# A change to a kernel

A Trainium2 kernel in Tile for eight cores. Each change is traced through the code before it is run; then its result is given, and at the end why.

## The inputs

From the reference program:

~~~python
D_MODEL = 1024
BATCH = 1
SEQ = 512
DEPTH = 2
MIX_WIDTH = D_MODEL
DIFF_HEADS = 4
DIFF_QK_DIM = 64
DIFF_V_DIM = 2 * DIFF_QK_DIM
A_QK = DIFF_HEADS * 2 * DIFF_QK_DIM
A_WIDTH = DIFF_HEADS * DIFF_V_DIM
Q_BLOCK = 128
B_WIDTH = MIX_WIDTH - A_WIDTH
CONV_GROUPS = 8
CONV_WIDTH = 3
EVEN_IN = 2 * A_QK + A_WIDTH + 3 * B_WIDTH
EVEN_SPLITS = (A_QK, 2 * A_QK, 2 * A_QK + A_WIDTH,
               2 * A_QK + A_WIDTH + B_WIDTH, 2 * A_QK + A_WIDTH + 2 * B_WIDTH)
CHUNK = 128
SGU_WIDTH = MIX_WIDTH
SGU_GROUPS = 8
SGU_GROUP_DIM = SGU_WIDTH // SGU_GROUPS
ODD_IN = 2 * SGU_WIDTH
REL_BUCKETS = 32
REL_MAX_DIST = 128
FFN_HIDDEN = -(-8 * D_MODEL // (3 * 256)) * 256
N_EVEN = (DEPTH + 1) // 2
N_ODD = DEPTH // 2
RMS_EPS = 1e-6
kernel_name = "hybrid_diffattn_shortconv_sgu_block"
_first_inputs = setup_float32
_narrow_inputs = setup_float32
~~~

The reference program's inputs, by name, type and shape, before any split over the cores:

~~~text
x: bfloat16 [1, 512, 1024]
rel_bias: bfloat16 [32, 4]
w_in_even: bfloat16 [1, 1024, 3072]
diff_lambda: bfloat16 [1, 4, 64]
diff_subln_g: bfloat16 [1, 128]
conv_w: bfloat16 [1, 3, 512]
w_out_even: bfloat16 [1, 1024, 1024]
w_in_odd: bfloat16 [1, 1024, 2048]
sgu_ln_g: bfloat16 [1, 1024]
sgu_ln_b: bfloat16 [1, 1024]
sgu_w: bfloat16 [1, 8, 128, 128]
sgu_b: bfloat16 [1, 8, 128]
w_out_odd: bfloat16 [1, 1024, 1024]
norm_g: bfloat16 [2, 4, 1024]
w_gate: bfloat16 [2, 1024, 2816]
w_up: bfloat16 [2, 1024, 2816]
w_down: bfloat16 [2, 2816, 1024]
~~~

## The kernel

This version passes the check below. Parts that the changes do not touch are left out, as marked.

~~~python
import numpy as np
import ml_dtypes
import concourse.bass as bass
from concourse import mybir
BF = mybir.dt.bfloat16
F32 = mybir.dt.float32
ACT = mybir.ActivationFunctionType
ALU = mybir.AluOpType
AX = mybir.AxisListType
GROUPS = [list(range(8))]
ALL = ("core_a", "core_b", "hbm")
NEG = -1e30
def input_shard_spec():
    return {
        "rel_bias": (None, ("core_a", "core_b")),
        "conv_w": (None, None, ALL),
        "w_gate": (None, None, ALL),
        "w_up": (None, None, ALL),
        "w_down": (None, ALL, None),
        "w_out_odd": (None, ALL, None),
        "sgu_w": (None, ALL, None, None),
        "sgu_ln_g": (None, ALL),
# ... lines 23 to 25 left out
def _bucket(n):
    n = np.maximum(n, 0)
    nf = np.maximum(n, 1).astype(np.float32)
    large = 16 + (np.log(nf / np.float32(16)) / np.float32(np.log(8.0)) * np.float32(16)).astype(np.int32)
    return np.where(n < 16, n, np.minimum(large, 31))
C_ID, C_C, C_SE, C_SO, C_R, C_E4, C_TR, C_J = 0, 128, 256, 384, 512, 544, 672, 800
C_N = 928
# ... lines 33 to 63 left out
class Planner:
    HOP = 170
    def __init__(self):
        self.free = dict.fromkeys("PVAGS", 0)
        self.ev, self.waiting = {}, {}
        self.runnable, self.seq = [], 0
        self.end, self.eng = 0, None
        self.dma = 1000
        self.anchors = []
        self.filler, self.fill = None, 0.4
        self.banks = {"f": [(0, b) for b in (0, 1, 2, 3)], "a": [(0, b) for b in (4, 5)], "s": [(0, b) for b in (6, 7)]}
        self.bankq = {k: [] for k in self.banks}
        self.kind = {b: k for k, v in self.banks.items() for _, b in v}
    def spawn(self, gen, prio, ready=None):
        t = {"gen": gen, "prio": prio, "lb": self.end if ready is None else ready, "last": (0, None)}
        if ready is None:
            t["last"] = (self.end, self.eng)
        self.step(t, None)
# ... lines 82 to 104 left out
    def take(self, t, kind):
        self.banks[kind].sort()
        when, b = self.banks[kind].pop(0)
        t["lb"] = max(t["lb"], when)
        return b
    def put(self, b):
        k = self.kind[b]
        self.banks[k].append((self.end + 100, b))
        if self.bankq[k]:
            w = self.bankq[k].pop(0)
            self.step(w, self.take(w, k))
    def at(self, name, when=None):
        self.ev[name] = self.end + self.HOP if when is None else when
        for w in self.waiting.pop(name, []):
            w["lb"] = max(w["lb"], self.ev[name])
            self.step(w, None)
    def anchor(self, inst):
        self.anchors.append((self.end, inst))
    def moved(self, nbytes, delay, tail):
        self.dma = max(self.dma, self.end + delay) + nbytes / 360
        return self.dma + tail
    def begin(self, t, e):
        when, last = t["last"]
        return max(t["lb"], when + (20 if e == last else self.HOP), self.free[e])
    def choose(self):
        best = None
        for t, seq in self.runnable:
            _, start, e, dur = min((self.begin(t, e) + d, self.begin(t, e), e, d) for e, d in t["req"])
            key = (start, t["prio"], seq)
            if best is None or key < best[0]:
                best = (key, t, seq, e, dur)
        return best
    def run(self):
        while self.runnable:
            key, t, seq, e, dur = self.choose()
            self.runnable.remove((t, seq))
            if e == "P" and self.filler is not None:
                gap = key[0] - self.free["P"]
                if gap > 300:
                    self.filler(int(gap * self.fill / 230))
            self.start, self.eng = key[0], e
            self.end = self.start + dur
            self.free[e] = self.end
            t["last"], t["lb"] = (self.end, e), self.end
            self.note(t, e, dur)
            self.step(t, None)
        assert not self.waiting and not any(self.bankq.values()), (list(self.waiting), self.bankq)
    def note(self, t, e, dur):
        pass
def kernel(tc, ins, outs):
    nc = tc.nc
    V, S, G, PE, SP = nc.vector, nc.scalar, nc.gpsimd, nc.tensor, nc.sync
    out = outs[0]
    cst_np, oh_np, gs_np, pc_np = _constants()
    cst_d = nc.inline_tensor(cst_np, name="cst")
# ... lines 160 to 162 left out
    toep_d = nc.dram_tensor("toep", [1, 512], BF)
# ... lines 164 to 171 left out
    ):
        D = Planner()
        LAT = 950
        pid = SP.partition_id()
        count = [0]
        def ptile(b, shape, dt=F32):
            count[0] += 1
            return pp.tile(shape, dt, name=f"ps{count[0]}", offset=2048 * b)
        xt = [wp.tile([128, 1024], BF, name=f"xt{T}") for T in range(4)]
        cst = wp.tile([128, C_N], BF, name="cst_s")
        oh = wp.tile([33, 512], BF, name="oh")
        w_a = wp.tile([128, 8, 448], BF, name="w_a")
        tab = wp.tile([64, 1], BF, name="tab")
        V.memset(tab[:], NEG)
        warm = wp.tile([1, 2], F32, name="warm")
        V.memset(warm[:], 0.0)
        S.activation(warm[:, 1:2], warm[:, 0:1], ACT.Exp)
        zeros = wp.tile([128, 512], BF, name="zeros")
        V.memset(zeros[:], 0.0)
        def load_x(T):
            SP.dma_start(out=xt[T][:], in_=x_in[T * 128:(T + 1) * 128, :])
            D.at(f"x{T}", D.moved(262144, 1000, LAT))
        def load_wa(j):
            if j == 2:
                SP.dma_start(out=w_a[:, :, 128:256], in_=we[:, :, bass.ds((pid // 2) * 128 + 1024, 128)])
            else:
                c = (0, 64, 128, 256, 320, 384)[j]
                SP.dma_start(out=w_a[:, :, c:c + 64], in_=we[:, :, bass.ds(pid * 64 + 512 * j, 64)])
            D.at(f"wa{j}", D.moved(262144 * (2 if j == 2 else 1), 1000, LAT))
        SP.dma_start(out=tab[:32, :], in_=ins["rel_bias"][:, :])
        SP.dma_start(out=oh[:], in_=oh_d[:, :])
        D.moved(36000, 0, 0)
        load_x(0)
        SP.dma_start(out=cst[:, 0:128], in_=cst_d[:, 0:128])
        D.at("cst", D.moved(65536, 1000, LAT))
        load_wa(0)
        load_wa(1)
        gn = wp.tile([8, 128], BF, name="gn")
        G.dma_start(out=gn[:], in_=ins["norm_g"][0, 0, :].rearrange("(kt p) -> kt p", p=128))
        gsum = wp.tile([128, 256], F32, name="gsum_s")
        G.dma_start(out=gsum[:], in_=gs_d[:, :])
        cw = wp.tile([64, 3], BF, name="cw")
        G.dma_start(out=cw[:], in_=ins["conv_w"][0].rearrange("j c -> c j"))
        dl = wp.tile([128, 256], BF, name="dl")
        G.dma_start(out=dl[:], in_=ins["diff_lambda"][0].rearrange("a d -> (a d)").unsqueeze(0).broadcast_to([128, 256]))
        pcc = wp.tile([128, 34], BF, name="pcc")
        rows = wp.tile([1, 4, 128], BF, name="rows")
        pg = wp.tile([4, 8, 256], BF, name="pg")
        G.dma_start(out=pg[:], in_=ins["norm_g"].rearrange("l n (g c) -> g (l n) c", g=4))
        D.moved(400000, 0, 0)
        neghalf = wp.tile([128, 1], F32, name="neghalf")
        V.memset(neghalf[:], -0.5)
        ones_row = wp.tile([1, 128], BF, name="ones_row")
        V.memset(ones_row[:], 1.0)
        ident = cst[:, C_ID:C_ID + 128]
        identf = gsum[:, 128:256]
        w_oe = wp.tile([128, 8, 1024], BF, name="w_oe")
        w_oo = wp.tile([128, 1024], BF, name="w_oo")
        w_io = wp.tile([128, 8, 256], BF, name="w_io")
        sgw = wp.tile([128, 128], BF, name="sgw")
        w_g, w_u, w_d, w_dt = [], [], [], []
        for l in range(2):
            w_g.append(wp.tile([128, 8, 384], BF, name=f"wg{l}"))
            w_u.append(wp.tile([128, 8, 384], BF, name=f"wu{l}"))
            w_d.append(wp.tile([128, 2, 1024], BF, name=f"wd{l}"))
            w_dt.append(wp.tile([128, 1024], BF, name=f"wdt{l}"))
# ... lines 238 to 240 left out
        def weight_loads():
            yield "x1", 262144, xt[1][:], x_in[128:256, :]
            yield "wa2", 524288, w_a[:, :, 128:256], we[:, :, bass.ds((pid // 2) * 128 + 1024, 128)]
            yield "cst2", 205000, cst[:, 128:], cst_d[:, 128:]
            for j in (3, 4, 5):
                c = (0, 64, 128, 256, 320, 384)[j]
                yield f"wa{j}", 262144, w_a[:, :, c:c + 64], we[:, :, bass.ds(pid * 64 + 512 * j, 64)]
            yield "pcc", 20000, pcc[:], pc_d[bass.ds(pid, 1), :, :].rearrange("a p c -> (a p) c")
            yield "x2", 262144, xt[2][:], x_in[256:384, :]
            wo = ins["w_out_even"][0].rearrange("(kt p) c -> p kt c", p=128)
            for k in (4, 5):
                yield f"oe{k}", 262144, w_oe[:, k, :], wo[:, k, :]
            yield "x3", 262144, xt[3][:], x_in[384:512, :]
            for k in (6, 7, 0, 1, 2, 3):
                yield f"oe{k}", 262144, w_oe[:, k, :], wo[:, k, :]
            for l in range(2):
                for nm, w, src in (("g", w_g[l], "w_gate"), ("u", w_u[l], "w_up")):
                    wv = ins[src][l].rearrange("(kt p) c -> p kt c", p=128)
                    for k in (0, 4):
                        yield f"{nm}{l}{k}", 360448, w[:, k:k + 4, 0:352], wv[:, k:k + 4, :]
                for m in range(2):
                    yield f"d{l}{m}", 262144, w_d[l][:, m, :], ins["w_down"][l][m * 128:(m + 1) * 128, :]
                yield f"d{l}2", 196608, w_dt[l][0:96, :], ins["w_down"][l][256:352, :]
                if l == 0:
                    for u in (1, 0):
                        for k in (0, 4):
                            yield (f"io{u}{k}", 262144, w_io[:, k:k + 4, u * 128:(u + 1) * 128],
                                   wodd[:, k:k + 4, bass.ds(pid * 128 + 1024 * u, 128)])
                    yield "sgw", 65536, sgw[:], ins["sgu_w"][0, 0]
                    yield "oo", 262144, w_oo[:], ins["w_out_odd"][0]
        def loader():
            for name, nbytes, dst, src in weight_loads():
                while True:
                    yield "S", 400
                    if D.dma < D.end + 1600:
                        break
                dma = SP.dma_start(out=dst, in_=src)
                past = [i for e, i in D.anchors if e <= D.start]
                if past:
                    tc.add_manual_dep(dma.ins, past[-1].ins.name,
                                      mybir.DependencyInfo(mybir.DependencyClass.Sync, mybir.DependencyReason.DATA),
                                      reason="keeps the load from queueing ahead of the exchanges")
                D.at(name, D.moved(nbytes, 1000, LAT))
        def eps_rsqrt(o, ms, eps):
            me = wk.tile([128, 1], F32, name="me", tag="me", bufs=6)
            yield "V", 100
            V.tensor_scalar(out=me[:], in0=ms, scalar1=eps, scalar2=None, op0=ALU.add)
            yield "G", 560
            G.tensor_tensor(out=o[:], in0=me[:], in1=neghalf[:], op=ALU.pow)
        Q = range(4)
        a1 = [sp.tile([128, 192], BF, name=f"a1_{q}") for q in Q]
        hT = [[sp.tile([128, 8, 8, 16], BF, name=f"hT{n}_{q}") for q in Q] for n in range(3)]
        ff = [[sp.tile([128, 1024], BF, name=f"f{l}_{q}") for q in Q] for l in range(3)]
        stt = [sp.tile([128, 8, 6], F32, name=f"stt_{q}") for q in Q]
        fo = [sp.tile([128, 8, 256], BF, name=f"fo_{q}") for q in Q]
        shared = [b[:] for L in (a1, *hT, *ff, stt, fo) for b in L]
        with tc.collective(replica_groups=GROUPS, shared_outs=shared, sems=36) as cc, tc.manual_schedule():
            semi = iter(cc.sems)
            def send(ev, dst, src, nbytes, **pat):
                yield "G", 90
                sem = next(semi)
                inc = cc.remote_dma_broadcast_einops(dst, src, remote_sem=sem, **pat)
                cc.wait_inc(sem, inc, acquire=[dst])
                D.at(ev, D.moved(nbytes, 500, 500))
            toe = wp.tile([1, 512], BF, name="toe")
            bias = wp.tile([128, 512], BF, name="bias")
            gT = wp.tile([128, 8], F32, name="gT")
            lprod = wk.tile([128, 128], F32, name="lprod", tag="mx")
            lsum = wp.tile([128, 2], F32, name="lsum")
            lex = wp.tile([128, 2], F32, name="lex")
            lam = wp.tile([128, 1], F32, name="lam")
            coef = wp.tile([128, 1], F32, name="coef")
            pcf = wp.tile([128, 2], F32, name="pcf")
            dgw = wp.tile([64, 3, 64], BF, name="dgw")
            cwf = wp.tile([64, 3], F32, name="cwf")
            qT = wp.tile([64, 512], BF, name="qT")
            kT = wp.tile([64, 512], BF, name="kT")
            zT = wp.tile([64, 516], BF, name="zT")
            vv = wp.tile([128, 4, 128], BF, name="vv")
            bg = wp.tile([128, 4, 64], F32, name="bg")
            s1 = [sp.tile([128, 192], BF, name=f"s1_{q}") for q in Q]
            xo = [sp.tile([128, 256], F32, name=f"xo_{q}") for q in Q]
            pgb = wp.tile([128, 8, 256], BF, name="pgb")
            gsub = wp.tile([128, 128], F32, name="gsub")
            wsT = wp.tile([128, 128], BF, name="wsT")
            eln = wp.tile([128, 128], F32, name="eln")
            gcol = wp.tile([128, 1], F32, name="gcol")
            def gain0():
                b = yield "bank", "s"
                yield "ev", "cst"
                yield "P", 30
                gp = ptile(b, [128, 8], BF)
                PE.transpose(gp[:], gn[:], cst[0:8, C_ID:C_ID + 8])
                yield "V", 100
                V.tensor_copy(gT[:], gp[:])
                D.put(b)
                D.at("gT")
            def rel_bias():
                b = yield "bank", "s"
                yield "P", 430
                tp = ptile(b, [128, 512])
                PE.matmul(tp[:], lhsT=tab[0:33, 0:1].broadcast_to([33, 128]), rhs=oh[:], start=True, stop=True)
                yield "A", 480
                S.copy(toe[:], tp[0:1, :])
                yield "S", 400
                SP.dma_start(out=toep_d[:, :], in_=toe[:])
                stored = D.moved(0, 1000, LAT)
                yield "V", 250
                V.tensor_copy(bias[:, 0:256], tp[:, 0:1].broadcast_to([128, 256]))
                D.put(b)
                D.at("toep", stored)
                yield "ev", "toep"
                yield "S", 400
                SP.dma_start(out=bias[:, 256:512], in_=bass.AP(toep_d, 0, [[1, 128], [1, 256]]))
                D.at("bias", D.moved(70000, 1000, LAT))
            def lam_coef():
                yield "V", 300
                V.memset(zT[:, 0:4], 0.0)
                for j in range(2):
                    V.scalar_tensor_tensor(out=lprod[:, j * 64:(j + 1) * 64], in0=dl[:, j * 128:j * 128 + 64], scalar=1.0,
                                           in1=dl[:, j * 128 + 64:j * 128 + 128], op0=ALU.mult, op1=ALU.mult,
                                           accum_out=lsum[:, j:j + 1])
                yield "A", 150
                S.activation(lex[:], lsum[:], ACT.Exp)
                yield "ev", "pcc"
                yield "V", 600
                V.scalar_tensor_tensor(out=lam[:], in0=lex[:, 0:1], scalar=0.8 - 0.6, in1=lex[:, 1:2], op0=ALU.add, op1=ALU.subtract)
                V.tensor_copy(pcf[:], pcc[:, 32:34])
                V.tensor_scalar(out=coef[:], in0=lam[:], scalar1=pcf[:, 1:2], scalar2=pcf[:, 0:1], op0=ALU.mult, op1=ALU.add)
                V.tensor_copy(cwf[:], cw[:])
                for j in range(3):
                    V.tensor_scalar(out=dgw[:, j, :], in0=cst[0:64, C_ID:C_ID + 64], scalar1=cwf[:, j:j + 1], scalar2=None, op0=ALU.mult)
                D.at("coef")
                for i, (nm) in enumerate(("diff_subln_g", "sgu_ln_g", "sgu_ln_b")):
                    yield "G", 520
                    G.dma_start(out=rows[:, i, :], in_=ins[nm][:, :])
                    D.moved(3000, 0, 0)
                yield "G", 520
                G.dma_start(out=rows[:, 3, :], in_=ins["sgu_b"][0])
                D.at("rows", D.end + 2500)
                yield "ev", "rows"
                b = yield "bank", "s"
                yield "P", 60
                rp = ptile(b, [128, 128])
                PE.matmul(rp[:], lhsT=ones_row[:], rhs=rows[:, 0, :], start=True, stop=True)
                yield "V", 200
                V.tensor_scalar(out=gsub[:], in0=rp[:], scalar1=0.8, scalar2=None, op0=ALU.mult)
                D.put(b)
                D.at("gsub")
            def gains(j):
                b = yield "bank", "s"
                yield "P", 300
                gp = ptile(b, [128, 512])
                PE.matmul(gp[:], lhsT=cst[0:4, C_E4:C_E4 + 128], rhs=pg[:, 2 * j:2 * j + 2, :].rearrange("g n c -> g (n c)"),
                          start=True, stop=True)
                yield "AV", 490, 610
                (S.copy if D.eng == "A" else V.tensor_copy)(pgb[:, 2 * j:2 * j + 2, :].rearrange("p n c -> p (n c)"), gp[:])
                D.put(b)
                D.at(f"pg{j}")
            def norm0(T, rs, rb):
                junk = wk.tile([128, 1024], BF, name="junk0", tag="fs", bufs=3)
                ss = wk.tile([128, 1], F32, name="ss0", tag="ss0", bufs=4)
                yield "ev", f"x{T}"
                yield "A", 1000
                S.activation(junk[:], xt[T][:], ACT.Square, scale=1.0 / 32, accum_out=ss[:])
                yield from eps_rsqrt(rs, ss[:], 1e-6)
                D.at(f"rs{T}")
                b = yield "bank", "s"
                yield "P", 430
                rp = ptile(b, [128, 128])
                PE.matmul(rp[:], lhsT=rs[:, 0:1].broadcast_to([128, 128]), rhs=identf, start=True, stop=True)
                yield "AV", 190, 210
                (S.copy if D.eng == "A" else V.tensor_copy)(rb[:], rp[:])
                D.put(b)
                D.at(f"rb{T}")
            def stage_in(T, pr):
                hx = wk.tile([128, 8, 128], BF, name="hx", tag="hx")
                rs = wk.tile([128, 1], F32, name="rs0", tag="rs0", bufs=4)
                rb = wk.tile([128, 128], F32, name="rb", tag="rb")
                D.spawn(norm0(T, rs, rb), pr - .5, 0)
                yield "ev", f"x{T}"
                yield "ev", "cst"
                b = yield "bank", "f"
                b2 = yield "bank", "f"
                tp = [ptile(b, [128, 5, 128], BF), ptile(b2, [128, 3, 128], BF)]
                for k in range(8):
                    if k in (0, 5):
                        yield "P", 330 if k == 0 else 200
                    PE.transpose(tp[k // 5][:, k % 5, :], xt[T][:, k * 128:(k + 1) * 128], ident)
                yield "ev", "gT"
                def part(v):
                    if v:
                        yield "V", 740
                        D.anchor(V.tensor_tensor(out=hx[:, 0:5, :], in0=tp[0][:],
                                                 in1=gT[:, 0:5].unsqueeze(2).broadcast_to([128, 5, 128]), op=ALU.mult))
                    else:
                        for k in range(5, 8):
                            yield "A", 250
                            S.mul(hx[:, k, :], tp[1][:, k - 5, :], gT[:, k:k + 1])
                    D.put(b if v else b2)
                    D.at(f"hx{T}{v}")
                D.spawn(part(0), pr)
                D.spawn(part(1), pr)
                yield "ev", f"hx{T}0"
                yield "ev", f"hx{T}1"
                D.spawn(proj_qk(T, hx, rb), pr)
                D.spawn(proj_vb(T, hx, rs), pr)
                D.spawn(proj_ch(T, hx, rb), pr)
                D.spawn(own_x(T), pr + 1)
            def proj_qk(T, hx, rb):
                c = slice(T * 128, T * 128 + 128)
                yield "ev", "wa0"
                yield "ev", "wa1"
                b = yield "bank", "f"
                pq = ptile(b, [128, 128])
                for k in range(8):
                    if k % 4 == 0:
                        yield "P", 250
                    PE.matmul(pq[:], lhsT=w_a[:, k, 0:128], rhs=hx[:, k, :], start=k == 0, stop=k == 7)
                yield "ev", f"rb{T}"
                yield "V", 200
                V.scalar_tensor_tensor(out=qT[:, c], in0=pq[0:64, :], scalar=0.125, in1=rb[0:64, :], op0=ALU.mult, op1=ALU.mult)
                yield "V", 200
                V.tensor_tensor(out=kT[:, c], in0=pq[64:128, :], in1=rb[64:128, :], op=ALU.mult)
                D.put(b)
                D.at(f"qk{T}")
            def proj_vb(T, hx, rs):
                yield "ev", "wa2"
                yield "ev", "wa3"
                b = yield "bank", "f"
                pv = ptile(b, [128, 192])
                for k in range(8):
                    if k % 4 == 0:
                        yield "P", 360
                    PE.matmul(pv[:], lhsT=hx[:, k, :], rhs=w_a[:, k, 128:320], start=k == 0, stop=k == 7)
                yield "ev", f"rs{T}"
                yield "V", 200
                V.tensor_scalar(out=vv[:, T, :], in0=pv[:, 0:128], scalar1=rs[:], scalar2=None, op0=ALU.mult)
                yield "A", 200
                S.mul(bg[:, T, :], pv[:, 128:192], rs[:])
                D.put(b)
                D.at(f"vb{T}")
            def proj_ch(T, hx, rb):
                yield "ev", "wa4"
                yield "ev", "wa5"
                b = yield "bank", "f"
                pc = ptile(b, [128, 128])
                for k in range(8):
                    if k % 4 == 0:
                        yield "P", 250
                    PE.matmul(pc[:], lhsT=w_a[:, k, 320:448], rhs=hx[:, k, :], start=k == 0, stop=k == 7)
                yield "ev", f"rb{T}"
                hcs = wk.tile([64, 2, 128], F32, name="hcs", tag="xg")
                yield "V", 200
                V.tensor_tensor(out=hcs[:, 0], in0=pc[64:128, :], in1=rb[64:128, :], op=ALU.mult)
                yield "V", 200
                V.tensor_tensor(out=hcs[:, 1], in0=pc[0:64, :], in1=rb[0:64, :], op=ALU.mult)
                D.put(b)
                yield "G", 450
                G.tensor_tensor(out=zT[:, 4 + T * 128:132 + T * 128], in0=hcs[:, 0], in1=hcs[:, 1], op=ALU.mult)
                D.at(f"z{T}")
            def own_x(T):
                yield "ev", "pcc"
                b = yield "bank", "s"
                yield "P", 150
                xp = ptile(b, [128, 256])
                for g in range(4):
                    PE.matmul(xp[32 * g:32 * g + 32, :], lhsT=pcc[:, 0:32], rhs=xt[T][:, g * 256:(g + 1) * 256],
                              start=True, stop=True, tile_position=(0, 32 * g))
                yield "AV", 290, 340
                (S.copy if D.eng == "A" else V.tensor_copy)(xo[T][:], xp[:])
                D.put(b)
                D.at(f"xo{T}")
            def conv(T):
                yield "ev", f"z{T}"
                yield "ev", f"vb{T}"
                yield "ev", "coef"
                b = yield "bank", "s"
                yield "P", 150
                pcv = ptile(b, [128, 64])
                for j in range(3):
                    o = 2 + T * 128 + j
                    PE.matmul(pcv[:], lhsT=zT[:, o:o + 128], rhs=dgw[:, j, :], start=j == 0, stop=j == 2)
                yield "V", 140
                V.tensor_tensor(out=s1[T][:, 128:192], in0=pcv[:], in1=bg[:, T, :], op=ALU.mult)
                D.put(b)
                D.at(f"cv{T}")
            def attn(T, pr):
                nk = (T + 1) * 128
                D.spawn(conv(T), pr)
                yield "ev", f"qk{T}"
                yield "ev", "bias"
                yield "ev", "cst2"
                b = yield "bank", "f"
                yield "P", nk * .95
                lg = ptile(b, [128, 512])
                PE.matmul(lg[:, :nk], lhsT=qT[:, T * 128:(T + 1) * 128], rhs=kT[:, :nk], start=True, stop=False)
                PE.matmul(lg[:, :nk], lhsT=cst[:, C_J:C_J + 128], rhs=bias[:, 512 - nk:], start=False, stop=True)
                nm = wk.tile([128, 1], F32, name="nm", tag="nm")
                yield "V", 70 + 1.05 * nk
                D.anchor(V.reduce_max(nm[:], lg[:, :nk], axis=AX.X, negate=True))
                p = wk.tile([128, 512], BF, name="p", tag="p")
                sm = wk.tile([128, 1], F32, name="sm", tag="smx")
                yield "A", 240 + .83 * nk
                S.activation(p[:, :nk], lg[:, :nk], ACT.Exp, bias=nm[:], accum_out=sm[:])
                D.put(b)
                rc = wk.tile([128, 1], F32, name="rc", tag="rc")
                b = yield "bank", "f"
                yield "P", nk * .5
                pt_ps = ptile(b, [128, 4, 128], BF)
                for i in range(T + 1):
                    PE.transpose(pt_ps[:, i, :], p[:, i * 128:(i + 1) * 128], ident)
                pt = wk.tile([128, 4, 128], BF, name="pt", tag="pt")
                yield "V", 80 + .55 * nk
                V.tensor_copy(pt[:, :T + 1, :], pt_ps[:, :T + 1, :])
                D.put(b)
                yield "V", 100
                V.reciprocal(rc[:], sm[:])
                yield "ev", f"vb{T}"
                yield "ev", "coef"
                b = yield "bank", "s"
                yield "P", nk * .5
                po = ptile(b, [128, 128])
                for i in range(T + 1):
                    PE.matmul(po[:], lhsT=pt[:, i, :], rhs=vv[:, i, :], start=i == 0, stop=i == T)
                yield "V", 200
                V.tensor_scalar(out=s1[T][:, 0:128], in0=po[:], scalar1=rc[:], scalar2=coef[:], op0=ALU.mult, op1=ALU.mult)
                D.put(b)
                yield "ev", f"cv{T}"
                yield from send(f"a1{T}", a1[T][:], s1[T][:], 393216 // 8, rearrange="R (S i) n -> S (R i) n")
            def rstd(src, tag, then=None):
                junk = wk.tile([128, 256], BF, name="jk", tag="jk", bufs=1)
                ss = wk.tile([128, 1], F32, name="ss", tag="ss", bufs=6)
# ... lines 574 to 576 left out
                if then is not None:
                    then()
                b = yield "bank", "s"
                yield "P", 200
                tot = ptile(b, [128, 1])
                PE.matmul(tot[:], lhsT=gsum[:, 0:128], rhs=ss[:], start=True, stop=True)
                rs = wk.tile([128, 1], F32, name="rs", tag="rs", bufs=6)
                me = wk.tile([128, 1], F32, name="me", tag="me", bufs=6)
                yield "V", 100
                V.tensor_scalar(out=me[:], in0=tot[:], scalar1=1e-6, scalar2=None, op0=ALU.add)
                D.put(b)
                yield "G", 560
                G.tensor_tensor(out=rs[:], in0=me[:], in1=neghalf[:], op=ALU.pow)
                return rs
            def own_tail(b, mix, post, pre, q, tag, pr):
                mg = wk.tile([128, 256], F32, name="mg", tag="mg", bufs=3)
                yield "ev", f"pg{post // 2}"
                def gain():
                    yield "V", 350
                    V.tensor_tensor(out=mg[:], in0=mix[:], in1=pgb[:, post, :], op=ALU.mult)
                    D.at(tag + "mg")
                rs = yield from rstd(mix[:], tag + "sq", lambda: D.spawn(gain(), pr))
                yield "ev", tag + "mg"
                D.put(b)
                if pre is None:
                    ob = wk.tile([128, 256], BF, name="ob", tag="ob")
                    yield "V", 340
                    V.scalar_tensor_tensor(out=ob[:], in0=mg[:], scalar=rs[:], in1=xo[q][:], op0=ALU.mult, op1=ALU.add)
                    yield from send(f"fo{q}", fo[q][:], ob[:], 524288, repeat="R p c -> S p R c")
                    yield "ev", f"fo{q}"
                    for g in range(4):
                        yield "SA"[g % 2 if q == 3 else 0], 400
                        eng = S if q == 3 and g % 2 else SP
                        eng.dma_start(out=out[0, q * 128:(q + 1) * 128, g * 256:(g + 1) * 256].rearrange("(r i) c -> i r c", r=8),
                                      in_=fo[q][32 * g:32 * g + 16, :, :])
                    return
                yield "V", 340
                D.anchor(V.scalar_tensor_tensor(out=xo[q][:], in0=mg[:], scalar=rs[:], in1=xo[q][:], op0=ALU.mult, op1=ALU.add))
                rs = yield from rstd(xo[q][:], tag + "sq2")
                yield "ev", f"pg{pre // 2}"
                hn = wk.tile([128, 256], BF, name="hn", tag="hn", bufs=3)
                yield "V", 340
                D.anchor(V.scalar_tensor_tensor(out=hn[:], in0=xo[q][:], scalar=rs[:], in1=pgb[:, pre, :], op0=ALU.mult, op1=ALU.mult))
                b = yield "bank", "s"
                yield "P", 130
                tp = ptile(b, [128, 2, 128], BF)
                for j in range(2):
                    PE.transpose(tp[:, j, :], hn[:, j * 128:(j + 1) * 128], ident)
                ho = wk.tile([128, 8, 16], BF, name="ho", tag="ho", bufs=4)
                yield "AV", 210, 190
                (S.copy if D.eng == "A" else V.tensor_copy)(ho[:].rearrange("p (g j) m -> p j g m", j=2), tp[:].rearrange("p j (g m) -> p j g m", g=4)[:, :, :, 0:16])
                D.put(b)
                n = pre // 2 - 1
                yield from send(f"h{n}{q}", hT[n][q][:], ho[:], 262144, repeat="R p k m -> S p R k m")
            def own_attn(q, pr):
                yield "ev", f"a1{q}"
                b = yield "bank", "a"
                yield "P", 250
                o2 = ptile(b, [128, 256])
                PE.matmul(o2[:, 0:128], lhsT=cst[:, C_C:C_C + 128], rhs=a1[q][:, 0:128], start=True, stop=True)
                for par, c in ((0, C_SE), (1, C_SO)):
                    PE.matmul(o2[64 * par:64 * par + 64, 128:256], lhsT=a1[q][:, 128:192], rhs=cst[:, c:c + 128],
                              start=True, stop=True, tile_position=(0, 64 * par))
                cT = wk.tile([128, 4, 32], BF, name="cT", tag="cT")
                junk = wk.tile([128, 128], BF, name="jo", tag="jo", bufs=1)
                ss = wk.tile([128, 1], F32, name="sso", tag="sso")
                yield "A", 270
                S.activation(junk[:], o2[:, 0:128], ACT.Square, scale=float(128 ** -0.5), accum_out=ss[:])
                def conv_rows():
                    yield "AV", 170, 200
                    (S.copy if D.eng == "A" else V.tensor_copy)(cT[:].rearrange("p r i -> p (r i)"), o2[:, 128:256])
                    D.at(f"cT{q}")
                D.spawn(conv_rows(), pr)
                rs = wk.tile([128, 1], F32, name="rso", tag="rso")
                yield from eps_rsqrt(rs, ss[:], 1e-5)
                an = wk.tile([128, 128], BF, name="an", tag="an")
                yield "ev", "gsub"
                yield "V", 210
                V.scalar_tensor_tensor(out=an[:], in0=o2[:, 0:128], scalar=rs[:], in1=gsub[:], op0=ALU.mult, op1=ALU.mult)
                yield "ev", f"cT{q}"
                D.put(b)
                b = yield "bank", "s"
                yield "P", 70
                at = ptile(b, [128, 128], BF)
                PE.transpose(at[:], an[:], ident)
                aT = wk.tile([128, 4, 32], BF, name="aT", tag="aT")
                yield "AV", 170, 140
                (S.copy if D.eng == "A" else V.tensor_copy)(aT[:].rearrange("p h i -> p (h i)"), at[:])
                D.put(b)
                for k in range(8):
                    yield "ev", f"oe{k}"
                yield "ev", f"xo{q}"
                b = yield "bank", "a"
                mix = ptile(b, [128, 256])
                for k in (4, 5, 6, 7, 0, 1, 2, 3):
                    if k % 2 == 0:
                        yield "P", 250
                    src = aT if k < 4 else cT
                    for g in range(4):
                        PE.matmul(mix[32 * g:32 * g + 32, :], lhsT=src[:, k % 4, :], rhs=w_oe[:, k, g * 256:(g + 1) * 256],
                                  start=k == 4, stop=k == 3, tile_position=(0, 32 * g))
                yield from own_tail(b, mix, 1, 2, q, f"oa{q}", pr)
            def own_sum(l, post, pre, q, pr):
                yield "ev", f"f{l}{q}"
                b = yield "bank", "a"
                yield "P", 150
                mix = ptile(b, [128, 256])
                for g in range(4):
                    PE.matmul(mix[32 * g:32 * g + 32, :], lhsT=cst[:, C_R:C_R + 32], rhs=ff[l][q][:, g * 256:(g + 1) * 256],
                              start=True, stop=True, tile_position=(0, 32 * g))
                yield from own_tail(b, mix, post, pre, q, f"o{l}{q}", pr)
            def exchange(l, q, parts, need):
                fs = wk.tile([128, 1024], BF, name="fs", tag="fs", bufs=3)
                for e in need:
                    yield "ev", e
                def half(c):
                    b = yield "bank", "f"
                    pd = ptile(b, [128, 512])
                    for m, (lh, w) in enumerate(parts):
                        yield "P", 240
                        PE.matmul(pd[:], lhsT=lh, rhs=w[:, c * 512:(c + 1) * 512], start=m == 0, stop=m == len(parts) - 1)
                    yield "AV", 490, 610
                    D.anchor((S.copy if D.eng == "A" else V.tensor_copy)(fs[:, c * 512:(c + 1) * 512], pd[:]))
                    D.put(b)
                    D.at(f"fs{l}{q}{c}")
# ... lines 702 to 706 left out
            def ffn(l, q, pr):
                wg, wu, wd, wdt = w_g[l], w_u[l], w_d[l], w_dt[l]
                h = hT[2 * l][q]
                yield "ev", f"h{2 * l}{q}"
                bs, ps_ = [], []
                for nm, w in (("g", wg), ("u", wu)):
                    for k in (0, 4):
                        yield "ev", f"{nm}{l}{k}"
                    bs.append((yield "bank", "f"))
                    ps_.append(ptile(bs[-1], [128, 3, 128]))
                    for m in range(3):
                        for k in range(8):
                            if k % 4 == 0:
                                yield "P", 240
                            PE.matmul(ps_[-1][:, m, :].rearrange("p (r i) -> p r i", r=8), lhsT=w[:, k, m * 128:(m + 1) * 128],
                                          rhs=h[:, :, k, :], start=k == 0, stop=k == 7)
                    if nm == "g":
                        th = wk.tile([128, 3, 128], F32, name="th", tag="th")
                        def act(gate, th):
                            yield "A", 390
                            S.activation(th[:], gate[:], ACT.Tanh, scale=0.5)
                            yield "V", 480
                            D.anchor(V.scalar_tensor_tensor(out=th[:], in0=th[:], scalar=1.0, in1=gate[:], op0=ALU.add, op1=ALU.mult))
                            D.put(bs[0])
                            D.at(f"th{l}{q}")
                        D.spawn(act(ps_[0], th), pr)
                hid = wk.tile([128, 3, 128], BF, name="hid", tag="hid")
                yield "ev", f"th{l}{q}"
                yield "V", 480
                V.scalar_tensor_tensor(out=hid[:], in0=th[:], scalar=0.5, in1=ps_[1][:], op0=ALU.mult, op1=ALU.mult)
                D.put(bs[1])
                parts = [(hid[:, m, :], wd[:, m, :] if m < 2 else wdt[:, :]) for m in range(3)]
                yield from exchange(2 * l, q, parts, [f"d{l}{m}" for m in range(3)])
            def sgu_consts():
                yield "ev", "sgw"
                yield "ev", "rows"
                wm = wk.tile([128, 128], BF, name="wm", tag="wm", bufs=1)
                yield "V", 200
                V.tensor_tensor(out=wm[:], in0=sgw[:], in1=cst[:, C_TR:C_TR + 128], op=ALU.mult)
                b = yield "bank", "s"
                yield "P", 70
                t_ps = ptile(b, [128, 128], BF)
                PE.transpose(t_ps[:], wm[:], ident)
                yield "V", 150
                V.tensor_copy(wsT[:], t_ps[:])
                D.put(b)
                b = yield "bank", "s"
                yield "P", 100
                g_ps = ptile(b, [128, 129])
                PE.matmul(g_ps[:, 0:128], lhsT=ones_row[:], rhs=rows[:, 2, :], start=True, stop=True)
                PE.matmul(g_ps[:, 128:129], lhsT=rows[:, 1, :], rhs=ones_row[:, 0:1], start=True, stop=True)
                lnb = wk.tile([128, 128], BF, name="lnb", tag="lnb", bufs=1)
                yield "V", 300
                V.tensor_copy(lnb[:], g_ps[:, 0:128])
                V.tensor_copy(gcol[:], g_ps[:, 128:129])
                D.put(b)
                b = yield "bank", "s"
                yield "P", 120
                e_ps = ptile(b, [128, 128])
                PE.matmul(e_ps[:], lhsT=lnb[:], rhs=wsT[:], start=True, stop=False)
                PE.matmul(e_ps[:], lhsT=ones_row[:], rhs=rows[:, 3, :], start=False, stop=True)
                yield "V", 200
                V.tensor_copy(eln[:], e_ps[:])
                D.put(b)
                D.at("sgc")
            def sgu(q, pr):
                yield "ev", f"h1{q}"
                yield "ev", "sgc"
                for u in (1, 0):
                    for k in (0, 4):
                        yield "ev", f"io{u}{k}"
                b = yield "bank", "a"
                pz = ptile(b, [128, 2, 128])
                uT = wk.tile([128, 128], F32, name="uT", tag="uT", bufs=4)
                vT = wk.tile([128, 128], BF, name="vT", tag="vT")
# ... lines 782 to 789 left out
                def gelu_u():
                    yield "A", 200
                    S.activation(uT[:], pz[:, 0, :], ACT.Gelu)
                    D.put(b)
                    D.at(f"uT{q}")
                D.spawn(gelu_u(), pr)
                bv = yield "bank", "s"
                yield "P", 70
                vp = ptile(bv, [128, 128], BF)
                so = wk.tile([128, 6], F32, name="so", tag="so", bufs=4)
# ... lines 800 to 802 left out
                vt = wk.tile([128, 128], BF, name="vt", tag="vt", bufs=4)
                def keep_v():
                    yield "AV", 170, 140
                    (S.copy if D.eng == "A" else V.tensor_copy)(vt[:], vp[:])
                    D.put(bv)
                    D.at(f"vt{q}")
                D.spawn(keep_v(), pr)
                yield from send(f"st{q}", stt[q][:], so[:], 24576, repeat="R p s -> S p R s")
                yield "ev", f"st{q}"
                mv = wk.tile([128, 2], F32, name="mv", tag="mv", bufs=4)
                yield "V", 200
                V.bn_aggr(out=mv[:], in_=stt[q][:])
                rs = wk.tile([128, 1], F32, name="rsl", tag="rsl", bufs=4)
                yield from eps_rsqrt(rs, mv[:, 1:2], 1e-5)
                vn = wk.tile([128, 128], BF, name="vn", tag="vn")
                yield "ev", f"vt{q}"
                yield "V", 150
                D.anchor(V.tensor_scalar(out=vn[:], in0=vt[:], scalar1=mv[:, 0:1], scalar2=rs[:], op0=ALU.subtract, op1=ALU.mult))
                bm = yield "bank", "s"
                yield "P", 70
                pm = ptile(bm, [128, 128])
                PE.matmul(pm[:], lhsT=vn[:], rhs=wsT[:], start=True, stop=True)
                mx = wk.tile([128, 128], F32, name="mx", tag="mx")
                yield "V", 210
                V.scalar_tensor_tensor(out=mx[:], in0=pm[:], scalar=gcol[:], in1=eln[:], op0=ALU.mult, op1=ALU.add)
                D.put(bm)
                yield "ev", f"uT{q}"
                s3 = wk.tile([128, 128], BF, name="s3", tag="s3")
                yield "V", 210
                V.tensor_tensor(out=s3[:], in0=mx[:], in1=uT[:], op=ALU.mult)
                yield from exchange(1, q, [(s3[:], w_oo)], ["oo"])
            def keep_warm(n):
                for kind in "saf":
                    ready = [b for when, b in D.banks[kind] if when <= D.free["P"]]
                    if ready and n:
                        t = ptile(ready[0], [128, 512])
                        for _ in range(n):
                            PE.matmul(t[:], lhsT=zeros[:, 0:128], rhs=zeros[:], start=True, stop=True)
                        return
            keep_warm(4)
            D.filler = keep_warm
            D.free["P"] = 2600
            D.free["V"] = 2300
            D.free["A"] = 1500
            D.spawn(gain0(), 0, 0)
            D.spawn(rel_bias(), -1, 2000 + LAT - 700)
            D.spawn(loader(), 9, 2000)
            for T in Q:
                D.spawn(stage_in(T, 10 + 2 * T), 10 + 2 * T, 0)
                D.spawn(attn(T, 3 + T), 3 + T, 0)
                D.spawn(own_attn(T, 2 + T / 10), 2 + T / 10, 0)
            D.spawn(lam_coef(), 5, 5500)
            for j in range(4):
                D.spawn(gains(j), 20, 9000 + 2500 * j)
            D.spawn(sgu_consts(), 20, 0)
            for q in Q:
                D.spawn(ffn(0, q, 30 + q), 30 + q, 0)
                D.spawn(own_sum(0, 3, 4, q, 1.5 + q / 10), 1.5 + q / 10, 0)
                D.spawn(sgu(q, 1.4 + q / 10), 1.4 + q / 10, 0)
                D.spawn(own_sum(1, 5, 6, q, 1 + q / 10), 1 + q / 10, 0)
                D.spawn(ffn(1, q, 40 + q), 40 + q, 0)
                D.spawn(own_sum(2, 7, None, q, q / 10), q / 10, 0)
            D.run()
~~~

## The check

Each version is built for the chip and then run in the instruction-level simulator with its race detector on. The run must end, and the outputs must be finite and agree with the reference within bounds. A version can fail by a data race, a semaphore race, a deadlock, NaN or inf, wrong values, a read of memory that it has not written, or a refusal by the build. The simulator fills memory that was never written with NaN and refuses most reads of bytes that still belong to an earlier tile. Tile gives a tile its slot at its first write; tiles of one tag take their slots in the order in which the code first writes them, while other ready work may be reordered; a deadlock over slots is found when the kernel is built.

## Change 1, to the kernel above

~~~diff
--- before.py
+++ after.py
@@ -272,7 +272,7 @@
             for name, nbytes, dst, src in weight_loads():
                 while True:
                     yield "S", 400
-                    if D.dma < D.end + 1600:
+                    if D.dma < D.end + 1150:
                         break
                 dma = SP.dma_start(out=dst, in_=src)
                 past = [i for e, i in D.anchors if e <= D.start]
@@ -353,6 +353,13 @@
                 yield "S", 400
                 SP.dma_start(out=bias[:, 256:512], in_=bass.AP(toep_d, 0, [[1, 128], [1, 256]]))
                 D.at("bias", D.moved(70000, 1000, LAT))
+            def taps():
+                yield "V", 100
+                V.tensor_copy(cwf[:], cw[:])
+                for j in range(3):
+                    yield "V", 150
+                    V.tensor_scalar(out=dgw[:, j, :], in0=cst[0:64, C_ID:C_ID + 64], scalar1=cwf[:, j:j + 1], scalar2=None, op0=ALU.mult)
+                D.at("taps")
             def lam_coef():
                 yield "V", 300
                 V.memset(zT[:, 0:4], 0.0)
@@ -362,15 +369,14 @@
                                            accum_out=lsum[:, j:j + 1])
                 yield "A", 150
                 S.activation(lex[:], lsum[:], ACT.Exp)
+                yield "V", 100
+                V.scalar_tensor_tensor(out=lam[:], in0=lex[:, 0:1], scalar=0.8 - 0.6, in1=lex[:, 1:2], op0=ALU.add, op1=ALU.subtract)
                 yield "ev", "pcc"
-                yield "V", 600
-                V.scalar_tensor_tensor(out=lam[:], in0=lex[:, 0:1], scalar=0.8 - 0.6, in1=lex[:, 1:2], op0=ALU.add, op1=ALU.subtract)
+                yield "V", 280
                 V.tensor_copy(pcf[:], pcc[:, 32:34])
                 V.tensor_scalar(out=coef[:], in0=lam[:], scalar1=pcf[:, 1:2], scalar2=pcf[:, 0:1], op0=ALU.mult, op1=ALU.add)
-                V.tensor_copy(cwf[:], cw[:])
-                for j in range(3):
-                    V.tensor_scalar(out=dgw[:, j, :], in0=cst[0:64, C_ID:C_ID + 64], scalar1=cwf[:, j:j + 1], scalar2=None, op0=ALU.mult)
                 D.at("coef")
+            def small_rows():
                 for i, (nm) in enumerate(("diff_subln_g", "sgu_ln_g", "sgu_ln_b")):
                     yield "G", 520
                     G.dma_start(out=rows[:, i, :], in_=ins[nm][:, :])
@@ -388,12 +394,12 @@
                 D.put(b)
                 D.at("gsub")
             def gains(j):
-                b = yield "bank", "s"
+                b = yield "bank", "f"
                 yield "P", 300
                 gp = ptile(b, [128, 512])
                 PE.matmul(gp[:], lhsT=cst[0:4, C_E4:C_E4 + 128], rhs=pg[:, 2 * j:2 * j + 2, :].rearrange("g n c -> g (n c)"),
                           start=True, stop=True)
-                yield "AV", 490, 610
+                yield "A", 490
                 (S.copy if D.eng == "A" else V.tensor_copy)(pgb[:, 2 * j:2 * j + 2, :].rearrange("p n c -> p (n c)"), gp[:])
                 D.put(b)
                 D.at(f"pg{j}")
@@ -405,7 +411,7 @@
                 S.activation(junk[:], xt[T][:], ACT.Square, scale=1.0 / 32, accum_out=ss[:])
                 yield from eps_rsqrt(rs, ss[:], 1e-6)
                 D.at(f"rs{T}")
-                b = yield "bank", "s"
+                b = yield "bank", "f"
                 yield "P", 430
                 rp = ptile(b, [128, 128])
                 PE.matmul(rp[:], lhsT=rs[:, 0:1].broadcast_to([128, 128]), rhs=identf, start=True, stop=True)
@@ -414,10 +420,12 @@
                 D.put(b)
                 D.at(f"rb{T}")
             def stage_in(T, pr):
+                for e in ("qk", "vb", "z") if T > 1 else ():
+                    yield "ev", f"{e}{T - 2}"
                 hx = wk.tile([128, 8, 128], BF, name="hx", tag="hx")
                 rs = wk.tile([128, 1], F32, name="rs0", tag="rs0", bufs=4)
                 rb = wk.tile([128, 128], F32, name="rb", tag="rb")
-                D.spawn(norm0(T, rs, rb), pr - .5, 0)
+                D.spawn(norm0(T, rs, rb), pr - .5, 0 if T < 2 else None)
                 yield "ev", f"x{T}"
                 yield "ev", "cst"
                 b = yield "bank", "f"
@@ -474,8 +482,11 @@
                         yield "P", 360
                     PE.matmul(pv[:], lhsT=hx[:, k, :], rhs=w_a[:, k, 128:320], start=k == 0, stop=k == 7)
                 yield "ev", f"rs{T}"
-                yield "V", 200
-                V.tensor_scalar(out=vv[:, T, :], in0=pv[:, 0:128], scalar1=rs[:], scalar2=None, op0=ALU.mult)
+                yield "AV", 250, 260
+                if D.eng == "A":
+                    S.mul(vv[:, T, :], pv[:, 0:128], rs[:])
+                else:
+                    V.tensor_scalar(out=vv[:, T, :], in0=pv[:, 0:128], scalar1=rs[:], scalar2=None, op0=ALU.mult)
                 yield "A", 200
                 S.mul(bg[:, T, :], pv[:, 128:192], rs[:])
                 D.put(b)
@@ -501,7 +512,7 @@
                 D.at(f"z{T}")
             def own_x(T):
                 yield "ev", "pcc"
-                b = yield "bank", "s"
+                b = yield "bank", "f"
                 yield "P", 150
                 xp = ptile(b, [128, 256])
                 for g in range(4):
@@ -514,7 +525,7 @@
             def conv(T):
                 yield "ev", f"z{T}"
                 yield "ev", f"vb{T}"
-                yield "ev", "coef"
+                yield "ev", "taps"
                 b = yield "bank", "s"
                 yield "P", 150
                 pcv = ptile(b, [128, 64])
@@ -743,14 +754,14 @@
                 wm = wk.tile([128, 128], BF, name="wm", tag="wm", bufs=1)
                 yield "V", 200
                 V.tensor_tensor(out=wm[:], in0=sgw[:], in1=cst[:, C_TR:C_TR + 128], op=ALU.mult)
-                b = yield "bank", "s"
+                b = yield "bank", "f"
                 yield "P", 70
                 t_ps = ptile(b, [128, 128], BF)
                 PE.transpose(t_ps[:], wm[:], ident)
                 yield "V", 150
                 V.tensor_copy(wsT[:], t_ps[:])
                 D.put(b)
-                b = yield "bank", "s"
+                b = yield "bank", "f"
                 yield "P", 100
                 g_ps = ptile(b, [128, 129])
                 PE.matmul(g_ps[:, 0:128], lhsT=ones_row[:], rhs=rows[:, 2, :], start=True, stop=True)
@@ -760,7 +771,7 @@
                 V.tensor_copy(lnb[:], g_ps[:, 0:128])
                 V.tensor_copy(gcol[:], g_ps[:, 128:129])
                 D.put(b)
-                b = yield "bank", "s"
+                b = yield "bank", "f"
                 yield "P", 120
                 e_ps = ptile(b, [128, 128])
                 PE.matmul(e_ps[:], lhsT=lnb[:], rhs=wsT[:], start=True, stop=False)
@@ -848,18 +859,20 @@
             D.spawn(rel_bias(), -1, 2000 + LAT - 700)
             D.spawn(loader(), 9, 2000)
             for T in Q:
-                D.spawn(stage_in(T, 10 + 2 * T), 10 + 2 * T, 0)
-                D.spawn(attn(T, 3 + T), 3 + T, 0)
-                D.spawn(own_attn(T, 2 + T / 10), 2 + T / 10, 0)
-            D.spawn(lam_coef(), 5, 5500)
+                D.spawn(stage_in(T, 10 * T + 3), 10 * T + 3, 0)
+                D.spawn(attn(T, 10 * T + 2), 10 * T + 2, 0)
+                D.spawn(own_attn(T, 10 * T + 1), 10 * T + 1, 0)
+            D.spawn(lam_coef(), 5, 5800)
+            D.spawn(taps(), 5, 5000)
+            D.spawn(small_rows(), 5, 8000)
             for j in range(4):
-                D.spawn(gains(j), 20, 9000 + 2500 * j)
-            D.spawn(sgu_consts(), 20, 0)
+                D.spawn(gains(j), 45, 15000 + 2500 * j)
+            D.spawn(sgu_consts(), 45, 0)
             for q in Q:
-                D.spawn(ffn(0, q, 30 + q), 30 + q, 0)
+                D.spawn(ffn(0, q, 50 + q), 50 + q, 0)
                 D.spawn(own_sum(0, 3, 4, q, 1.5 + q / 10), 1.5 + q / 10, 0)
                 D.spawn(sgu(q, 1.4 + q / 10), 1.4 + q / 10, 0)
                 D.spawn(own_sum(1, 5, 6, q, 1 + q / 10), 1 + q / 10, 0)
-                D.spawn(ffn(1, q, 40 + q), 40 + q, 0)
+                D.spawn(ffn(1, q, 60 + q), 60 + q, 0)
                 D.spawn(own_sum(2, 7, None, q, q / 10), q / 10, 0)
             D.run()
~~~

### Trace

1. The hunks, in order.
 - `loader`: the threshold 1600 becomes 1150, which affects when SP loads issue.
 - `taps()` is new: it writes `cwf` and `dgw` on V and posts event "taps".
 - `lam_coef`: `lam` moves ahead of the wait on "pcc", and the `cwf`/`dgw` work leaves.
 - `small_rows()` takes over the four `rows` DMAs and `gsub`.
 - `gains`, `norm0`, `own_x` and `sgu_consts` take PSUM kind "f" (banks 0-3) instead of "s" (6, 7). `gains` copies on A only.
 - `stage_in` for T > 1 waits on qk, vb and z of T-2 (tags hx, rs0, rb).
 - `proj_vb` may write `vv` on A.
 - `conv` waits on "taps" instead of "coef".
 - The spawns get new priorities and ready times.

2. Loader. The exit test `D.dma < D.end + 1150` is retried after each `yield "S", 400`, so `D.end` advances and the loop ends. The manual dependency names an anchor with `e <= D.start`, already emitted, so every edge points backward. A stricter threshold only delays loads.

3. `taps`. `cw` is filled by `G.dma_start(out=cw[:]...)` and `cst[:, 0:128]` by an SP load. Both are emitted before any spawn, so Tile has the producers. `cwf` is [64,3] F32, `dgw` is [64,3,64] BF, and the V instructions are the old ones. The conv matmul reads `dgw` only after `D.at("taps")`, posted after the third write. This closes.

4. The removed "coef" wait in `conv` carried something else: `V.memset(zT[:, 0:4], 0.0)` sits in `lam_coef`, ahead of "coef". Conv(0) reads from o = 2, so its first two taps touch columns 2 and 3. Can conv(0) now be emitted before the memset, with no producer for those columns?
 Conv(0) needs "z0", which needs wa4 and wa5. Planner DMA clock: 1000 +100 (tables) +728 (x0) +182 (cst) +728 +728 (wa0, wa1) +1111 = 4577. Loader, by bytes alone and so at the earliest: x1 5305, wa2 6761, cst2 7331, wa3 8059, wa4 8787, wa5 9515. With `LAT` 950, wa5 is ready no earlier than 10465. Conv(0) therefore cannot start before about 10500, whatever the threshold, since a stricter one only moves this later.

5. The memset's request is ready at 5800 with priority 5. `choose` orders by start first, then priority. On V before 10500, the printed work at lower numbers is gain0 (0), rel_bias (-1) and stage_in(0) with its norm (2.5, 3), about 1.3 us in all; attn(0) (2) adds an early reduction and copies of a few hundred ns each. V has an opening for the 300 ns request thousands of ns before conv(0). Memset first, conv later, and Tile records the edge. Conv(1) starts at column 130 and does not read those columns.

6. `lam_coef`: `lam` reads only `lex`, written by the preceding Exp, so it needs nothing from pcc. `pcf` and `coef` still follow `yield "ev", "pcc"`. Attention still waits on "coef" before using `coef[:]`.

7. `small_rows`: the rows DMAs read only inputs. `gsub` waits on "rows" and takes an "s" bank, as its text did before. `sgu_consts` waits on "rows"; `own_attn` waits on "gsub". All names are posted.

8. Do the bank moves create a circular wait on the four f banks? `proj_qk(T)` and `proj_ch(T)` hold f while waiting for `rb{T}`, and `norm0(T)` now needs f to post it. Four such holders from two values of T, with both norms unserved, would stall and trip `assert not self.waiting`.
 T=0: stage_in(0) has banks 0 and 1 at spawn. x1 is posted when the loader issues it, near 3.5 us, and stage_in(1) can then ask for its two banks. stage_in(0)'s parts, of which part(1) ends near 4.4 us, return 0 and 1. proj_qk(0) asks for one f bank; norm0(0) (A to 3778, V, G to about 4800) asks for one too, releasing it after one matmul and one copy.

9. Later T: stage_in(2) passes only when qk0, vb0 and z0 are posted, so no T=0 projection holds a bank. stage_in(3) likewise ends T=1. At most two T values project at once. Norm0(2) starts with x2 near 11.2 us and asks for f near 13; proj_qk(3) cannot ask before x3 (about 13.4) plus transposes and parts, near 14.8. Arrival order serves norm0(2) first, and so does priority (22.5 against 33). A stage_in holding one bank while asking for a second is not circular: any projection alongside belongs to the other T, and the remaining banks belong to holders that finish on their own.

10. The queue rule lives in `step`, which is left out. If `gains` takes its f bank at spawn and keeps it until 15000, it still needs only P and A afterwards, so it delays but waits for no event. own_x and sgu_consts also hold f through one matmul group and a copy. ffn's g bank is released by its own spawned `act`.

11. PSUM bytes: rp is 512, xp 1024, gp 2048, g_ps 516 per partition; each fits one bank. `put` uses `self.kind[b]`, so the bank returns to f. A copy precedes each `put`, so `keep_warm`, which picks only listed banks, cannot overwrite live data.

12. Slots. The default depth of `wk` is left out. hx(T-2) is last read by the three projections, rb(T-2) by qk and ch. qk, vb and z are posted after those reads, so hx(T) and rb(T) are written with at most one other live tile. rs0 has bufs=4 for four tiles. hcs ("xg") has at most two in flight. For pt and rc, attn(2) needs qk2, later than 13 us, while attn(0) needs only vb0, coef (near 11 us) and an s bank. That s pool is now less crowded.

13. `S.mul(vv[:, T, :], pv[:, 0:128], rs[:])` has the form of the `bg` line: ScalarE reading PSUM, writing SBUF, with a [128,1] scale. The Trainium skill allows that read and warns against two engines on one bank at once. Either engine may write vv, but the bg read follows as the next request of the same task, and Tile serialises accesses of two engines to one tensor's bank.

14. Semaphores: a1 4, h 12, partial sums 12, fo 4, st 4 total 36, equal to `sems=36` if the unseen part of `exchange` sends once per call. The plan does not depend on pid, so all cores take them in one order.

15. Weighing: the riskiest new access is conv(0) reading `zT[:, 2:4]` without "coef"; the 5800 start of `lam_coef` against wa5's 10465 closes it. The second risk is the f pool, closed by the new T-2 wait together with the arrival order given in steps 8 and 9. No fault follows from the printed lines, so the version is expected to pass, with the unseen `step` and pool depths as the remaining doubt.

Verdict before the run: it passes the check (chance of passing: 84 in 100).

### Result

The version passed the check.

## Why change 1 passed

A near version deadlocked:

~~~text
concourse.bass_interp.DeadlockException: Deadlock detected!
Tile rb_256 (needed by I-462, InstTensorCopy from kernel.py::419) is waiting for a slot of tag 'rb' (without tag= or offset=, a tile's tag is its name) of pool 'wk' (bufs=2); all of that tag's slots are held by rb_246, rb_251.
Tile ps29_463 (needed by I-469, InstMatmult from kernel.py::465) is waiting for a slot of tag 'offset=2048 bytes=2048 bufs=1 align_bytes=32' of pool 'pp' (bufs=1); all of that tag's slots are held by ps28_453.
If the tiles on a line above must be live at the same time, raise bufs= for their tag or give some of them another tag.
[cut]
~~~

From that version to this one:

~~~diff
--- before.py
+++ after.py
@@ -421,8 +421,10 @@
                 D.at(f"rb{T}")
             def stage_in(T, pr):
+                for e in ("qk", "vb", "z") if T > 1 else ():
+                    yield "ev", f"{e}{T - 2}"
                 hx = wk.tile([128, 8, 128], BF, name="hx", tag="hx")
                 rs = wk.tile([128, 1], F32, name="rs0", tag="rs0", bufs=4)
                 rb = wk.tile([128, 128], F32, name="rb", tag="rb")
-                D.spawn(norm0(T, rs, rb), pr - .5, 0)
+                D.spawn(norm0(T, rs, rb), pr - .5, 0 if T < 2 else None)
                 yield "ev", f"x{T}"
                 yield "ev", "cst"
~~~

The tightest place is `rb`: the near version's message gives `wk` `bufs=2`, and four values of T each take one. A tile gets its slot at its first write, here the copy in `norm0`, and `rb` of T needs the slot of T-2 back. Its readers are `proj_qk` and `proj_ch`.

The added `yield "ev", f"{e}{T - 2}"` keeps `stage_in(T)` from going on, and so from spawning `norm0(T)`, until qk, vb and z of T-2 are posted. Those posts follow the last reads of `rb` (qk, z) and `hx` (vb also). So every reader precedes the next write in code order, and at most one other `rb` is live.

Without the wait, `rb_256`, needed by a TensorCopy, found both slots held by `rb_246` and `rb_251`. The printed lines place that copy in `norm0` and the blocked matmul, most likely, in `proj_qk`; it waits for bank 1, an "f" bank, held by `ps28_453`. Likely the copy sat ahead of the old tiles' remaining readers in the written order, which `tc.manual_schedule()` keeps on each engine. Which T and which bank holder closed the cycle is cut from the message. The rule on slots comes from the check's text and the message.

On a chip. No chip run of this version is shown, and a pass in the simulator leaves that open.

The trace in hindsight. The forecast was right. Step 12 decided it: `rb(T)` is written with at most one other live tile; step 9 gives the same wait's effect on the f banks. Some details are false. Step 10 says `sgu_consts` holds f "through one matmul group and a copy"; for `g_ps` it is two matmuls, each with `start=True`, and two copies. Step 9 says norm0(2) "starts with x2 near 11.2 us and asks for f near 13"; the added wait spawns `norm0(2)` only when z0 is posted, and from step 4's 10465 for wa5 the requests of `proj_ch(0)` put that after 12 us, so it asks near 14, still ahead of the 14.8 given for proj_qk(3). Step 8's "G to about 4800" leaves out that `part(1)` has the earlier start and keeps VectorE until the 4.4 us the step itself gives, so GpSimd ends past 5 us. Step 5's list of work at lower numbers leaves out the projections that `stage_in(0)` spawns at its own priority 3, such as the two 200 ns VectorE requests of `proj_qk(0)`; the opening of thousands of ns remains. The outcome is untouched.

Step 8 looked for a planner stall at `assert not self.waiting`; the near version instead got past planning and deadlocked in Tile's slots, which only step 12 addresses. Its open depth is settled for `rb` by the message: 2. Steps 8 to 10 rested on the left-out `step`, step 14 on the left-out part of `exchange`; the pass settles that both suffice for this plan.

To carry over. When generated tasks share a tag with two slots and the planner may reorder them, check that every reader of the tile two trips back is emitted before the new tile's first write, and that an explicit event, not estimated timing, makes it so.
